# A change to a kernel

A Trainium2 kernel in raw Bass. Each change is traced through the code before it is run; then its result is given, and at the end why.

## The inputs

From the reference program:

~~~python
D_MODEL = 1024
BATCH = 1
SEQ = 256
DEPTH = 2
N_EVEN = (DEPTH + 1) // 2
N_ODD = DEPTH // 2
D_FF = 2816
N_MOD = 9
EPS = 1e-6
ATT_HEADS = 4
ATT_QK_DIM = 64
ATT_V_DIM = 2 * ATT_QK_DIM
QK_COLS = ATT_HEADS * 2 * ATT_QK_DIM
ATT_WIDTH = ATT_HEADS * ATT_V_DIM
Q_BLOCK = 128
POOL_WINDOWS = (2, 4, 8, 16)
POOL_GROUPS = len(POOL_WINDOWS)
POOL_WIDTH = D_MODEL // 2
POOL_GROUP_DIM = POOL_WIDTH // POOL_GROUPS
AB_IN_WIDTH = 2 * QK_COLS + ATT_WIDTH + POOL_WIDTH
MIX_WIDTH = ATT_WIDTH + POOL_WIDTH
CONV_WIDTH = D_MODEL
CONV_K = 3
DN_HEADS = 4
DN_HEAD_DIM = 128
DN_KEY_DIM = DN_HEADS * DN_HEAD_DIM
DN_VAL_DIM = DN_HEADS * DN_HEAD_DIM
DN_CONV = 4
DN_CHUNK = 64
CV_CHANNELS = 512
CV_KERNEL = 31
MLA_HEADS = 4
MLA_Q_LORA = 384
MLA_KV_LORA = 256
MLA_NOPE = 128
MLA_ROPE = 64
MLA_V = 128
ATTN_BLOCK = 128
ROPE_THETA = 10000.0
N_BRANCHES = 3
DEEPNORM_ALPHA = (2 * DEPTH) ** 0.25
DEEPNORM_BETA = (8 * DEPTH) ** -0.25
NORM_EPS = 1e-5
D_IN = sum(IN_SIZES)
def setup_inputs(seed=0):
    out = dict(first_inputs(seed))
    for name, value in second_inputs(seed + 1).items():
        if name != "x":
            out[name + "_2"] = value
    return out
def setup_inputs(seed=0):
    import zlib
    import numpy as np
    out = dict(_drawn_inputs(seed))
    spreads = {}
    factors = {'qk_norm_g': 3.956,
     'lambda_q1': 8.0,
     'lambda_q2': 2.885,
     'subln_g': 2.708,
     'b_gate_2': 8.0,
     'dn_a_log_2': 4.011,
     'dn_dt_bias_2': 3.927,
     'dn_norm_w_2': 8.0,
     'cv_glu_b_2': 8.0,
     'cv_dw_b_2': 8.0,
     'cv_ln_g_2': 8.0,
     'cv_ln_b_2': 8.0,
     'cv_b_pw2_2': 8.0,
     'mla_q_norm_w_2': 8.0,
     'mla_w_uq_2': 2.761,
     'mla_kv_norm_w_2': 8.0}
    for name, (base, spread) in spreads.items():
        noise = np.random.default_rng([zlib.crc32(name.encode()), seed]).standard_normal(out[name].shape)
        drawn = base * np.exp(spread * noise) if base else spread * noise
        out[name] = jnp.asarray(drawn.astype(out[name].dtype))
    for name, factor in factors.items():
        out[name] = (out[name] * factor).astype(out[name].dtype)
    return out
~~~

## The kernel

This version passes the check below. Parts that the changes do not touch are left out, as marked.

~~~python
import math
from contextlib import ExitStack
import concourse.bass as bass
from concourse import mybir
F32 = mybir.dt.float32
F32R = mybir.dt.float32r
BF16 = mybir.dt.bfloat16
I32 = mybir.dt.int32
ALU = mybir.AluOpType
ACT = mybir.ActivationFunctionType
AX = mybir.AxisListType.X
ds = bass.ds
P = 128
T = 256
TT = T // P
D = 1024
KT = D // P
DFF = 2816
PAIRS = DFF // 256
RING = 3
CH = 2048
HEADS = 4
# ... lines 23 to 47 left out
def block_kernel(nc, a, out):
    keep = ExitStack()
    with keep:
# ... lines 51 to 60 left out
        y_hi = sb("y_hi", [P, KT, T], F32R)
        y_lo = sb("y_lo", [P, KT, T], F32R)
# ... lines 63 to 96 left out
        cols1 = sb("cols1", [P, 58])
# ... lines 98 to 169 left out
        gate = carve(KT, T)
        stage, sig, ptmp = silu_g, shaped(hid[:], (2, T)), shaped(silu_g[:], (2, T))
        z_act, glu = shaped(flat(spare), (4, T)), shaped(flat(probs), (4, T))
# ... lines 173 to 194 left out
        raw_d, d_hi, d_lo = flat(work), flat(y_hi), flat(y_lo)
# ... lines 196 to 199 left out
        ps = keep.enter_context(nc.psum_tensor("ps", [P, 8, 512], F32))
# ... lines 201 to 243 left out
        evac = sem("evac")
        y_made = sem("y_made")
        y_hi_ready = sem("y_hi_ready")
        y_lo_ready = sem("y_lo_ready")
# ... lines 248 to 281 left out
        glu_ready = sem("glu_ready")
# ... lines 283 to 305 left out
        branch_free = sem("branch_free")
# ... lines 307 to 361 left out
        def score_at(it, heads):
            if heads == 2:
                return ps[:, 6 + it % 2, :].rearrange("p (j n) -> p j n", j=2)
            bank = 4 + it % 3
            return ps[:, bank:bank + 1, 0:T]
# ... lines 367 to 384 left out
        def pos(g):
            return g if g < 3 else g + 1 if g < 21 else g + 3
        def call_y(l, j):
            return 8 + 10 * l + j
        def call_e(l, j):
            return 8 + 29 * l + j
        CB_GATE, CB_GLU, CB_DW, CB_LNG, CB_LNB, CB_PW2, CB_QN, CB_KVN, CB_DN = 0, 24, 32, 36, 40, 44, 52, 55, 57
        block = keep.enter_context(nc.Block())
        @block.sync
        def _(sp):
# ... lines 395 to 399 left out
            def load(src, kt, wait=True):
                s = slot_free(wait)
                n = src.shape[-1]
                dst = raw[s][:, 0:kt * n].rearrange("p (k n) -> p k n", k=kt)
                if kt > 1:
                    sp.dma_start(dst[:, kt // 2:kt, :], src[:, kt // 2:kt, :]).then_inc(landed[s], 16)
                    sp.dma_start(dst[:, 0:kt // 2, :], src[:, 0:kt // 2, :]).then_inc(landed[s], 16)
                else:
                    sp.dma_start(dst[:, :, 0:n // 2], src[:, :, 0:n // 2]).then_inc(landed[s], 16)
                    sp.dma_start(dst[:, :, n // 2:n], src[:, :, n // 2:n]).then_inc(landed[s], 16)
# ... lines 410 to 430 left out
            def ffn_rest(wg, wu, wd, c, gains=None):
# ... lines 432 to 446 left out
                src = rows_of(wd, PAIRS - 1)
                dst = raw_d.rearrange("p (k n) -> p k n", k=2)
                sp.dma_start(dst[:, 0:1, :], src[:, 0:1, :]).then_inc(d_landed, 16)
                sp.dma_start(dst[:, 1:2, :], src[:, 1:2, :]).then_inc(d_landed, 16)
# ... lines 451 to 496 left out
            for lo_, hi_, src in rows:
                sp.dma_start(a_rows[lo_:hi_, :], src).then_inc(params_in, 16)
# ... lines 499 to 512 left out
            with sp.Fori(0, 2) as l:
# ... lines 514 to 529 left out
                def branch(name):
                    for j in range(2):
                        load(cols_of(lay(name, l), 512 * j, 512), 4)
# ... lines 533 to 538 left out
                branch("dn_w_o_2")
                gates(1)
                gates(2)
                branch("cv_w_pw2_2")
                branch("mla_w_o_2")
                sp.wait_ge(y_lo_ready, call_y(l, 4))
# ... lines 545 to 558 left out
        def _(pool):
# ... lines 560 to 563 left out
            def select_of(view, src, op, base, pattern, mult):
                g.affine_select(out=view, in_=src, compare_op=op, fill=0.0, base=base,
# ... lines 566 to 687 left out
            with pool.Fori(0, 2) as l:
                pool.wait_ge(h_ready, at_half(3 * l + 6, 1, 1))
                for name, r0, n in (("b_gate_2", CB_GATE, 24),
                                    ("cv_glu_b_2", CB_GLU, 8), ("cv_dw_b_2", CB_DW, 4), ("cv_ln_g_2", CB_LNG, 4),
                                    ("cv_ln_b_2", CB_LNB, 4), ("cv_b_pw2_2", CB_PW2, 8), ("mla_q_norm_w_2", CB_QN, 3),
# ... lines 693 to 702 left out
                pool.wait_ge(glu_ready, l * 2 + 2)
                for sh in range(TAPS):
# ... lines 705 to 709 left out
                    for t in (3,):
                        wcol = cols3[:, 4 * j + t:4 * j + t + 1]
                        if sh == 0:
                            g.tensor_tensor(conv[:, t, :], glu[:, t, :], bc(wcol, (P, T)), ALU.mult)
                            pool.drain()
                            g.tensor_scalar(conv[:, t, :], conv[:, t, :], cols1[:, CB_DW + t:CB_DW + t + 1], None, ALU.add)
                        else:
                            g.tensor_scalar(ptmp[:, 0, 0:T - sh], glu[:, t, 0:T - sh], wcol, None, ALU.mult)
# ... lines 718 to 727 left out
        def _(pe):
# ... lines 729 to 739 left out
            def cols_chunk(bank, vh, vl, kt=KT, n=256, waits=None, order=None, first=0, ms=None):
                s = take()
                h = w_hi[s][:, 0:kt * n].rearrange("p (k n) -> p k n", k=kt)
                lw = w_lo[s][:, 0:kt * n].rearrange("p (k n) -> p k n", k=kt)
                order = order or list(range(kt))
                for m in ms or range(n // P):
                    dst = ps[:, bank + m // 2, T * (m % 2):T * (m % 2) + T]
                    for i, k in enumerate(order):
                        if m == 0 and waits is not None:
                            waits(i)
                        last = split_mm(dst, h[:, k, m * P:m * P + P], lw[:, k, m * P:m * P + P],
                                        vh[:, first + k, :], vl[:, first + k, :], i == 0, i == kt - 1)
                if not ms or ms[-1] == n // P - 1:
                    used(last)
            def x_ready(c, t, half):
                pe.wait_ge(x_lo_ready, at_half(c, t, half))
            def turn_x(c, t, src):
                for half in range(2):
                    pe.wait_ge(h_ready, at_half(c, t, half))
                    for i in range(4):
                        k = 4 * half + i
                        last = pe.transpose(ps[:, 4 + 2 * t + half, i * P:i * P + P], src[:, t, k * P:k * P + P], ident[:])
# ... lines 762 to 771 left out
            def to_model(h, lw, vh, vl, t, first, final):
                n = len(vh)
                for k in range(n):
                    for b in range(2):
                        cols = slice(512 * b, 512 * b + 512)
                        last = split_mm(ps[:, 4 + 2 * t + b, :], vh[k], vl[k], h[:, k, cols], lw[:, k, cols],
                                        first and k == 0, final and k == n - 1)
# ... lines 779 to 782 left out
            def down(h, lw, t, first=False, final=False):
                return to_model(h, lw, [hid_hi[:, t, k, :] for k in range(2)], [hid_lo[:, t, k, :] for k in range(2)],
                                t, first, final)
# ... lines 786 to 805 left out
            def ffn(f, c, src, src_next, grp=None, params=None):
# ... lines 807 to 811 left out
                def pair(i, first=False, with_gates=False):
# ... lines 813 to 827 left out
                    down(*rows_in(s), 0, first)
                    used(down(*rows_in(s), 1, first))
# ... lines 830 to 834 left out
                turn_x(c, 1, src)
# ... lines 836 to 886 left out
            def mixer_start(c, src, n):
                repeat_last(20)
                turn_x(c, 1, src)
                repeat_last(n)
            def by_half(c):
                def waits(i):
                    if i % 4 == 0:
                        x_ready(c, 1, i // 4)
                return waits
            def out_rows(s, ks, t, first=False, final=False):
                xs = slice(t * P, t * P + P)
                return to_model(*rows_in(s, len(ks)), [y_hi[:, k, xs] for k in ks], [y_lo[:, k, xs] for k in ks],
                                t, first, final)
            def head_sums(tiles, src, bank, ready, value):
                pe.wait_ge(ready, value)
                for i in range(tiles):
                    for t in range(TT):
                        c = i * TT + t
                        last = pe.matmul(ps[:, bank, c:c + 1], src[:, i, t * P:t * P + P], ones[:, 0:1],
                                         start=True, stop=True)
                last.then_inc(hd_stats, 1)
            def head_rows(call, n, bank):
                pe.wait_ge(hd_diag, call + 1)
                for i in range(0, n, 4):
                    w = min(4, n - i)
                    last = pe.matmul(ps[:, bank + i // 4, 0:w * P], ones[:], diag[:, i:i + w, :], start=True, stop=True)
                last.then_inc(hd_rows, 1)
            def attention(item0, heads, score, v_tiles, first=None, fill=None, last_turn=None):
# ... lines 915 to 924 left out
                def turn(it):
                    pe.wait_ge(at_weights, item0 + (it + 1))
                    for kt in range(it // HEADS + 1):
                        last = pe.transpose(ps[:, 2, kt * P:kt * P + P], weights[:, kt * P:kt * P + P], ident[:])
                    last.then_inc(at_turned, 1)
                def values(it):
# ... lines 931 to 936 left out
                    for kt in range(b + 1):
                        last = pe.matmul(dst, v_tiles[:, kt, h * P:h * P + P], turned[:, kt, :],
                                         start=(kt == 0), stop=(kt == b))
# ... lines 940 to 942 left out
                if first:
                    first()
# ... lines 945 to 972 left out
            def mix_a0():
                def by_tokens(s, first_k, t, bank):
# ... lines 975 to 977 left out
                    for i in range(4):
                        k = first_k + i
                        last = split_mm(ps[:, bank, :], x_hi[:, k, xs], x_lo[:, k, xs], h[:, i, :], lw[:, i, :],
# ... lines 981 to 1015 left out
                for j in range(4):
                    pe.wait_ge(evac, j + 1)
                    cols_chunk(j % 2, x_hi, x_lo)
                    if j == 2:
                        pe.wait_ge(evac, 4)
                        head_squares(range(4))
                pe.wait_ge(evac, 6)
# ... lines 1023 to 1028 left out
                def score(h, j, b, dst):
                    if h >= 2:
                        pe.wait_ge(hd_scaled, 2)
                    elif h == 0:
# ... lines 1033 to 1039 left out
                def pool_sums():
                    pe.wait_ge(pooled, 1)
                    pe.wait_ge(evac, 8)
# ... lines 1043 to 1055 left out
                def fill(it):
# ... lines 1057 to 1059 left out
                    elif it == 5:
                        out_slots.append(take())
                        pe.wait_ge(y_lo_ready, 1)
                        pe.wait_ge(y_hi_ready, 2)
                        out_rows(out_slots[0], (4, 5), 0, first=True)
                        half_sums(0)
                    elif it == 6:
                        out_slots.append(take(1))
                        pe.wait_ge(y_lo_ready, 2)
# ... lines 1069 to 1078 left out
                def last_turn():
                    pe.wait_ge(at_probs, 8)
                    used(out_rows(out_slots[0], (4, 5), 1, first=True))
                attention(0, 2, score, v_tok, pool_sums, fill, last_turn)
                s1, s2 = out_slots[1], take(1)
                pe.wait_ge(y_lo_ready, 3)
# ... lines 1085 to 1090 left out
                pe.wait_ge(y_lo_ready, 4)
# ... lines 1092 to 1094 left out
            def mix_a1():
                def turn(j, first):
                    if not first:
                        pe.wait_ge(c_copied, j)
                    cols_chunk(0, x_hi, x_lo, waits=by_half(4) if first else None)
                    if not first:
                        pe.wait_ge(cx_read, j)
                    cols_chunk(1, x_hi, x_lo)
                    if not first:
                        pe.wait_ge(y_made, j + 2)
                    cols_chunk(2, x_hi, x_lo)
# ... lines 1106 to 1114 left out
                pe.wait_ge(y_lo_ready, 5)
                out_rows(s0, (0, 1), 0, first=True)
                used(out_rows(s0, (0, 1), 1, first=True))
                slots = [take(j) for j in range(2)]
                for j in range(2):
                    pe.wait_ge(y_lo_ready, 6 + j)
                    out_rows(slots[j], (2 * j + 2, 2 * j + 3), 0)
                slots.append(take(2))
                pe.wait_ge(y_lo_ready, 8)
# ... lines 1124 to 1135 left out
            def mix_b(l):
                evac0 = call_e(l, 0)
                def proj(g, n=256, waits=None):
                    if g >= 3:
                        pe.wait_ge(evac, evac0 + (g - 2))
                    cols_chunk(g % 3, x_hi, x_lo, n=n, waits=waits)
                for g in range(3):
                    proj(g, waits=by_half(border_b(l, 0)) if g == 0 else None)
# ... lines 1144 to 1202 left out
                pe.wait_ge(evac, evac0 + 15)
# ... lines 1204 to 1268 left out
                    pe.matmul(dst[:, P:T], s_state[:, h, :], q_dec[:, h, :], start=True, stop=False)
                    last = pe.matmul(dst[:, P:T], u_sb[:, 4 + h, :], qk_dec[:, 4 + h, :], start=False, stop=True)
                last.then_inc(o_mm, 1)
                head_rows(call_h(l, 1), 4, 3)
                proj(18)
                pe.wait_ge(hd_scaled, l + 3)
                head_sums(4, work, 3, hd_sq, sq_at(l, 1))
                proj(19)
                head_rows(call_h(l, 2), 8, 4)
                proj(20)
                pe.wait_ge(mla_w, l * 32 + 32)
                for h in range(HEADS):
                    for k in range(3):
# ... lines 1282 to 1297 stand in the diff
                                  low[:, k, :], start=(k == 0), stop=(k == 2))
                for h in range(HEADS):
                    for k in range(2):
                        last = pe.matmul(ps[:, 6 + h // 2, T * (h % 2):T * (h % 2) + T], ukv[:, k, 256 * h:256 * h + P],
                                         low[:, 3 + k, :], start=(k == 0), stop=(k == 1))
                last.then_inc(mla_mm, 1)
                proj(22)
                pe.wait_ge(mla_sb, l * 3 + 2)
                for i in range(2):
                    pe.matmul(ps[:, 4 + i, :], rot[:], q_rope[:, 2 * i:2 * i + 2, :], start=True, stop=True)
                pe.matmul(ps[:, 3, 0:T], rot[:], k_rope[:], start=True, stop=True).then_inc(rot_mm, 1)
                ukv_v = ukv[:].rearrange("p k (h n) -> p k h n", h=HEADS)
# ... lines 1310 to 1327 left out
                pe.wait_ge(evac, evac0 + 25)
                def score(h, j, b, dst):
                    pe.matmul(dst, q_nope[:, h, P * b:P * b + P], k_nope[:, h, 0:P * (b + 1)], start=True, stop=False,
                              skip_group_check=True)
                    pe.matmul(dst, q_rope[:, h, P * b:P * b + P], k_rope[:, 0:P * (b + 1)], start=False, stop=False,
                              skip_group_check=True)
                def first():
                    cols_chunk(7, x_hi, x_lo)
                def fill(it):
                    g, m = 26 + it // 2, it % 2
                    if it < 6:
                        if it == 0:
                            pe.wait_ge(cv_scaled, l * 2 + 2)
# ... lines 1341 to 1350 stand in the diff
                for j in range(2):
                    s = take()
                    out_rows(s, (j,), 0, first=j == 0)
                    used(out_rows(s, (j,), 1, first=j == 0))
                slots = [take()]
                y_pair(1)
                out_rows(slots[0], (2, 3), 0)
                slots.append(take(1))
                y_pair(2)
                out_rows(slots[1], (4, 5), 0)
                slots.append(take(2))
                y_pair(3)
# ... lines 1363 to 1381 left out
        def _(act):
# ... lines 1383 to 1396 left out
            def first_half():
                chunk_here()
                round_of(slice(0, chunk_cols(at.n) // 2))
            def second_half():
                n = chunk_cols(at.n)
                round_of(slice(n // 2, n)).then_inc(hi_ready, 1)
                at.n += 1
            def ahead(n):
                while at.n < min(n, limit[0]):
                    convert()
# ... lines 1407 to 1511 left out
            def y_round(count0, made, src, pair):
                act.wait_ge(y_made, made)
                f(y_hi[:, 2 * pair:2 * pair + 2, :], src[:, 2 * pair:2 * pair + 2, :], ACT.Copy)\
                    .then_inc(y_hi_ready, 1)
            def mix_a0(b):
# ... lines 1517 to 1520 left out
                for t in range(TT):
                    f(v_tok[:, t, :], ps[:, t, :], ACT.Copy).then_inc(evac, 1)
                for j in range(4):
                    ahead(b + j + 6)
                    chunk_done(b + j + 3)
                    src = ps[:, j % 2, :].rearrange("p (k n) -> p k n", k=2)
                    f(qk[:, 2 * j:2 * j + 2, :], src, ACT.Copy)
                    f(work[:, 2 * j:2 * j + 2, :], src, ACT.Square).then_inc(evac, 1)
                ahead(b + 10)
                chunk_done(b + 7)
                for t in range(TT):
                    f(u_tok[:, t, :], ps[:, 2 + t, :], ACT.Copy).then_inc(evac, 1)
                ahead(b + 11)
                def pool_out(i):
                    act.wait_ge(pool_mm, i // 2 + 1)
                    src = pooled_at(i)
                    col = a_cols[:, 49 + i:50 + i]
                    f(work[:, 4 + i, :], src, ACT.Copy, scale=col)
                    return f(y_hi[:, 4 + i, :], src, ACT.Copy, scale=col)
                def heads_out(t):
                    act.wait_ge(at_out, 4 * t + 4)
                    src = ps[:, t, :].rearrange("p (h n) -> p h n", h=HEADS)
                    f(heads_by_half[:, t, :, :], src, ACT.Copy)
                    f(work[:, 0:4, t * P:t * P + P], src, ACT.Square).then_inc(hd_sq, 1)
                def heads_round(t):
                    act.wait_ge(y_made, t + 1)
                    ts = slice(t * P, t * P + P)
                    f(y_hi[:, 0:4, ts], work[:, 0:4, ts], ACT.Copy).then_inc(y_hi_ready, 1)
                def between(it):
# ... lines 1550 to 1552 left out
                    elif it < 5:
# ... lines 1554 to 1558 left out
                    elif it == 6:
# ... lines 1560 to 1584 left out
            def mixer_end(e, c):
                ahead(e + 4)
                squared(c, 0)
                first_half()
                normed(c, 0)
                second_half()
# ... lines 1591 to 1614 left out
            def mix_b(l):
                n0 = B_MIX
                def bank(g):
                    return ps[:, g % 3, :]
                def arrived(g):
                    ahead(n0 + pos(g) + 3)
                    chunk_done(n0 + pos(g))
                def act_qkv(g):
                    act.wait_ge(conv_done, l * 6 + (g + 1))
                    pair = qkv[:, 2 * g:2 * g + 2, :]
                    last = f(pair, pair, ACT.Silu)
                    if g < 4:
                        act.drain()
                        last = f(work[:, 2 * g:2 * g + 2, :], pair, ACT.Square)
                    last.then_inc(qkv_act, 1)
                def gate_out(g):
# ... lines 1631 to 1637 stand in the diff
                        last = f((gate_b if br == 2 else gate)[:, m, :], src[:, T * i:T * i + T],
                                 ACT.Identity if br == 2 else ACT.Sigmoid,
                                 bias=cols1[:, CB_GATE + 8 * br + m:CB_GATE + 8 * br + m + 1])
                    last.then_inc(evac, 1)
                for g in range(6):
                    arrived(g)
                    if g:
                        act.wait_ge(conv_done, l * 6 + g)
                    f(stage[:], bank(g), ACT.Copy)
                    for i in range(2):
# ... lines 1648 to 1653 stand in the diff
                        chunk_done(n0 + 3)
                        f(k_rope[:], ps[0:64, 3, 0:T], ACT.Copy)
                        f(kr_ab, ps[0:KR_AB, 3, 0:T], ACT.Copy).then_inc(kr_out, 1)
                    if g == 3:
                        act.wait_ge(ab_mm, l + 1)
                        f(ab[:], ps[:, 3, T:T + TT * KR_AB].rearrange("p (t n) -> p t n", t=TT)[:, :, 64:KR_AB], ACT.Copy)\
                            .then_inc(ab_copied, 1)
                    if g == 4:
                        act.wait_ge(ab_in, l + 1)
                        f(gl[:, 2, :], gl[:, 1, :], ACT.Exp)
                        f(gl[:, 3, :].rearrange("p (t h) -> p t h", t=TT), ab[:, :, 4:8], ACT.Exp, scale=-1.0)
                        f(gl[:, 4, 0:4], head_par[:, 0, :], ACT.Exp).then_inc(ab_exp, 1)
                for g in (6, 7):
# ... lines 1667 to 1673 stand in the diff
                    if g == 11:
                        act.wait_ge(glu_ready, l * 2 + 1)
                    for i in range(2):
                        t = 2 * p + i
                        c = CB_GLU + 4 * gated + t
# ... lines 1679 to 1684 stand in the diff
                f(gl[:, 8, 4:8], gl[:, 11, 0:4], ACT.Exp)
# ... lines 1686 to 1691 stand in the diff
                for g in range(12, 17):
                    low_out(g)
                act.drain()
                f(work[:, 4:8, :], low[:, 0:4, :], ACT.Square)
                f(weights[:], low[:, 4, :], ACT.Square).then_inc(hd_sq, 1)
                def half_out(dst, bank, h, ready, done, value):
                    act.wait_ge(ready, value)
                    f(dst[:, 4 * h:4 * h + 4, :], ps[:, bank + h, :].rearrange("p (h n) -> p h n", n=P), ACT.Copy)\
                        .then_inc(done, 1)
                for s in range(1, LEVELS):
                    for h in range(2):
                        half_out(tmat, 4, h, t_mm, t_copied, l * HALVES + (2 * s - 1 + h))
# ... lines 1704 to 1710 stand in the diff
                gate_out(17)
                act.wait_ge(o_mm, l + 1)
                f(out_sb[:], two_banks(6), ACT.Copy)
                f(work[:, 0:4, :], two_banks(6), ACT.Square).then_inc(hd_sq, 1)
                gate_out(18)
                gate_out(19)
                for i in range(2):
                    y_round(0, 6 * l + (7 + i), work, i)
                gate_out(20)
                act.wait_ge(mla_mm, l * 3 + 1)
                f(q_rope[:], ps[0:64, 6:8, :].rearrange("p b (k n) -> p (b k) n", k=2), ACT.Copy).then_inc(mla_sb, 1)
                gate_out(21)
                act.wait_ge(mla_mm, l * 3 + 2)
                f(q_nope[:], two_banks(4), ACT.Copy)
                f(k_nope[:], two_banks(6), ACT.Copy).then_inc(mla_sb, 1)
                gate_out(22)
                act.wait_ge(mla_mm, l * 3 + 3)
                f(v_mla[:], ps[:, 6:8, :], ACT.Copy).then_inc(mla_sb, 1)
                act.wait_ge(cv_dve, l + 1)
                act.wait_ge(cv_pool, l + 1)
                f(work[:, 4:8, :], conv[:], ACT.Square).then_inc(hd_sq, 1)
                gate_out(23)
                gate_out(24)
                for i in range(2):
                    act.wait_ge(cv_scaled, l * 2 + (i + 1))
                    for t in (2 * i, 2 * i + 1):
                        f(work[:, 4 + t, :], conv[:, t, :], ACT.Silu, scale=cols1[:, CB_LNG + t:CB_LNG + t + 1],
                          bias=cols1[:, CB_LNB + t:CB_LNB + t + 1])
# ... lines 1739 to 1747 stand in the diff
                    src = ps[:, i, :].rearrange("p (k n) -> p k n", k=2)
                    f(work[:, 4 + 2 * i:6 + 2 * i, :], src, ACT.Copy)
                    f(y_hi[:, 4 + 2 * i:6 + 2 * i, :], src, ACT.Copy).then_inc(y_hi_ready, 1)
                ahead(n0 + 36)
                f(gate_b[:], gate_b[:], ACT.Sigmoid).then_inc(gate_sig, 1)
# ... lines 1753 to 1760 stand in the diff
                ahead(e + 7)
            assert at.n == limit[0]
            with act.Fori(0, 2) as l:
                at.turns = l * LAYER_TURNS
                at.n = B0 + EARLY
                limit[0] = B0 + EARLY + B_LAYER_CH
                ffn(l * 2 + 4, B0, lambda: rounded_x(3 * l + 6, 1), None, lambda: rounded_x(border_b(l, 0), 0))
                act.wait_ge(lay_cols, l + 1)
                ahead(B_MIX + 3)
                rounded_x(border_b(l, 0), 1)
                mix_b(l)
                ffn(l * 2 + 5, B_FFN[1], lambda: rounded_x(border_b(l, 1), 1), None,
                    lambda: rounded_x(border_b(l, 2), 0))
                assert at.n == limit[0]
        @block.vector
        def _(dve):
# ... lines 1777 to 1786 left out
            def first_half():
                dve.wait_ge(hi_ready, at.count() + 1)
                rest_of(slice(0, chunk_cols(at.n) // 2))
            def second_half():
                n = chunk_cols(at.n)
                rest_of(slice(n // 2, n)).then_inc(lo_ready, 1)
                at.n += 1
            def ahead(n):
                while at.n < min(n, limit[0]):
                    convert()
# ... lines 1797 to 1803 left out
            def mean_moments(bank, n, eps, done):
                v.tensor_scalar(small[:, 0:4], ps[:, bank, 0:4], 1.0 / n, None, ALU.mult)
# ... lines 1806 to 1845 left out
            def centred_x(n, t):
                v.scalar_tensor_tensor(out=xt[:, t, :], in0=xt[:, t, :], scalar=ALPHA, in1=acc(t),
                                       op0=ALU.mult, op1=ALU.add)
                dve.drain()
                for half in range(2):
                    v.bn_stats(parts[:, t, half, :], xt[:, t, 512 * half:512 * half + 512])
                dve.drain()
                v.bn_aggr(mean_var[:, t, :], parts[:, t, :, :])
                dve.drain()
                v.tensor_scalar(n_moment[:, t:t + 1], mean_var[:, t, 1:2], 0.0, B_EPS, ALU.max, ALU.add)\
                    .then_inc(moments, 1)
                dve.wait_ge(ln_rows, 32 * (n - 6) + 32)
                v.scalar_tensor_tensor(out=x_work[:, t, :], in0=xt[:, t, :], scalar=mean_var[:, t, 0:1],
                                       in1=gain_shift[:, 0, :], op0=ALU.subtract, op1=ALU.mult)
                dve.drain()
            def scaled_x(n, t):
                dve.wait_ge(rstd_ready, 2 * n + (t + 1))
                for half in range(2):
                    cols = slice(512 * half, 512 * half + 512)
                    v.scalar_tensor_tensor(out=xt[:, t, cols], in0=x_work[:, t, cols], scalar=n_rstd[:, t:t + 1],
                                           in1=gain_shift[:, 1, cols], op0=ALU.mult, op1=ALU.add).then_inc(h_ready, 1)
# ... lines 1867 to 1883 left out
            def ada(grp, n):
                gates = len(gate_blocks(grp))
                for at_ in range(ada_at[0], ada_at[0] + n):
# ... lines 1887 to 1893 left out
                    elif step == KT:
# ... lines 1895 to 2035 left out
            def y_rest(count, whole, pair):
                dve.wait_ge(y_hi_ready, count)
                sl = slice(2 * pair, 2 * pair + 2)
                lo_of(y_lo[:, sl, :], whole[:, sl, :], y_hi[:, sl, :]).then_inc(y_lo_ready, 1)
            def head_scales_begin(call, bank, n, inv, eps):
                dve.wait_ge(hd_stats, call + 1)
                v.tensor_scalar(moment[:, 0:n], ps[:, bank, 0:n], inv, eps, ALU.mult, ALU.add).then_inc(hd_moment, 1)
            def head_scales(call, bank, n, inv, eps, meanwhile=None):
                head_scales_begin(call, bank, n, inv, eps)
# ... lines 2045 to 2086 left out
            def border_a(c, f_no):
                def border(made, rest, n):
                    for t in range(TT):
# ... lines 2090 to 2099 left out
                        else:
                            first_half()
                            square_moment(c, 1)
                            dve.wait_ge(rstd_ready, 2 * c + 2)
                            second_half()
# ... lines 2105 to 2115 left out
            def mixer_end(e, c, rows=None, rest=None):
# ... lines 2117 to 2127 left out
                first_half()
                square_moment(c, 1)
                dve.wait_ge(rstd_ready, 2 * c + 2)
                second_half()
# ... lines 2132 to 2134 left out
            def mix_a0(b):
# ... lines 2136 to 2147 left out
                def scaled(dst, src, gain, rows):
                    return v.scalar_tensor_tensor(out=dst, in0=src, scalar=gain, in1=rows, op0=ALU.mult, op1=ALU.mult)
# ... lines 2150 to 2171 left out
                def heads_rest(t):
                    ts = slice(t * P, t * P + P)
                    dve.wait_ge(y_hi_ready, t + 3)
                    lo_of(y_lo[:, 0:4, ts], work[:, 0:4, ts], y_hi[:, 0:4, ts]).then_inc(y_lo_ready, 1)
                def between(it):
                    if it in (0, 1):
                        ahead(b + 10 + it)
                    elif it == 3:
                        y_rest(1, work, 2)
                    elif it == 5:
                        y_rest(2, work, 3)
                        heads_moment(0)
                    elif it == 6:
                        heads_diag(0)
                    elif it == 7:
# ... lines 2187 to 2216 left out
            def mix_a1(b):
                for j in range(4):
# ... lines 2219 to 2246 left out
                    elif j == 3:
# ... lines 2248 to 2259 left out
            def mix_b(l):
                n0 = B_MIX
                def evacuated(g):
                    dve.wait_ge(evac, call_e(l, g + 1))
# ... lines 2264 to 2292 left out
                def taps(n):
                    for sh in range(tap_at[0], tap_at[0] + n):
                        j = TAPS - 1 - sh
                        for t in (0, 1, 2):
                            wcol = cols3[:, 4 * j + t:4 * j + t + 1]
                            if sh == 0:
                                v.tensor_scalar(conv[:, t, :], glu[:, t, :], wcol, cols1[:, CB_DW + t:CB_DW + t + 1],
                                                ALU.mult, ALU.add)
                            else:
                                v.scalar_tensor_tensor(out=conv[:, t, sh:T], in0=glu[:, t, 0:T - sh], scalar=wcol,
# ... lines 2303 to 2308 left out
                for g in range(6):
                    ahead(n0 + pos(g) + 3)
                    evacuated(g)
# ... lines 2312 to 2346 left out
                ahead(n0 + 13)
                evacuated(9)
                v.tensor_tensor(glu[:, 0:2, :], glu[:, 0:2, :], sig[:], ALU.mult).then_inc(glu_ready, 1)
                ahead(n0 + 14)
                dve.wait_ge(g_mm, l + 1)
                v.tensor_copy(gcol[:], ps[:, 3, 64:72])
                dve.drain()
                for c in range(2):
                    v.tensor_tensor(emat[:, 4 * c:4 * c + 4, :], ps[:, 4 + c, :].rearrange("p (h n) -> p h n", n=P),
                                    bc(gcol[:, 4 * c:4 * c + 4].unsqueeze(2), (P, 4, P)), ALU.subtract)
                v.tensor_tensor(gl[:, 11, 0:4], ps[:, 4, :].rearrange("p (h n) -> p h n", n=P)[:, :, P - 1],
                                gcol[:, 0:4], ALU.subtract)
# ... lines 2359 to 2370 stand in the diff
                for c in range(2):
                    cs = slice(4 * c, 4 * c + 4)
                    v.tensor_tensor(amat[:, cs, :], emat[:, cs, :], ps[:, 4 + c, :].rearrange("p (h n) -> p h n", n=P), ALU.mult)
# ... lines 2374 to 2386 stand in the diff
                    v.tensor_tensor(k_tok[:, c, :].rearrange("p (h n) -> p h n", n=P),
                                    ps[:, 4 + c, :].rearrange("p (h n) -> p h n", n=P),
                                    bc(col.unsqueeze(2), (P, 4, P)), ALU.mult)
                    last = v.tensor_tensor(v_beta[:, c, :].rearrange("p (h n) -> p h n", n=P),
# ... lines 2391 to 2410 stand in the diff
                v.tensor_scalar(moment[:, 2:4], ps[:, 3, 2:4], 1.0 / 256, B_EPS, ALU.mult, ALU.add).then_inc(hd_moment, 1)
                taps(4)
                dve.wait_ge(s_mm, l + 1)
                v.tensor_copy(s_state[:], ps[:, 7, :].rearrange("p (h n) -> p h n", n=P)).then_inc(s_ready, 1)
                taps(1)
                dve.wait_ge(ws_mm, l + 1)
                v.tensor_tensor(u_sb[:, 4:8, :], u_sb[:, 4:8, :], ps[:, 4, :].rearrange("p (h n) -> p h n", n=P), ALU.subtract)\
                    .then_inc(v_new, 1)
# ... lines 2419 to 2431 stand in the diff
                taps(1)
                dve.wait_ge(hd_rows, call_h(l, 2) + 1)
                for i in range(2):
                    sl = slice(2 * i, 2 * i + 2)
                    v.scalar_tensor_tensor(out=work[:, sl, :], in0=out_sb[:, sl, :], scalar=cols1[:, CB_DN:CB_DN + 1],
                                           in1=ps[:, 4 + i, :].rearrange("p (k n) -> p k n", k=2),
                                           op0=ALU.mult, op1=ALU.mult)
                    dve.drain()
                    v.tensor_tensor(work[:, sl, :], work[:, sl, :], z_act[:, sl, :], ALU.mult).then_inc(y_made, 1)
                for i in range(2):
                    y_rest(call_y(l, i + 1), work, i)
                ahead(n0 + 25)
# ... lines 2444 to 2447 left out
                for i in range(4):
                    last = v.tensor_tensor(merged[:, 2 * i:2 * i + 2, :], gate[:, 2 * i:2 * i + 2, :],
                                           ps[:, 4 + i, :].rearrange("p (k n) -> p k n", k=2), ALU.mult)
                last.then_inc(branch_free, 1)
# ... lines 2452 to 2467 left out
                ahead(n0 + 30)
                dve.wait_ge(hd_rstd, call_h(l, 3) + 1)
                mean_scales()
                make_diag(4, hd_diag)
                dve.wait_ge(hd_rows, call_h(l, 3) + 1)
                for i in range(2):
                    pair = conv[:, 2 * i:2 * i + 2, :]
                    v.tensor_tensor(pair, pair, bc(ps[:, 3, 0:T].unsqueeze(1), (P, 2, T)), ALU.mult)
                    dve.drain()
                    v.tensor_tensor(pair, pair, bc(ps[:, 3, T:2 * T].unsqueeze(1), (P, 2, T)), ALU.add)\
                        .then_inc(cv_scaled, 1)
                def between(it):
# ... lines 2480 to 2487 stand in the diff
                    y_rest(call_y(l, 5 + i), work, 2 + i)
# ... lines 2489 to 2496 stand in the diff
                ahead(n0 + 37)
                dve.wait_ge(gate_sig, l + 1)
                for i in range(5):
                    if i == 0:
                        chunk_done(n0 + 34)
                    elif i == 2:
                        ahead(n0 + 38)
                        chunk_done(n0 + 35)
                    elif i == 3:
                        ahead(n0 + 39)
                    if i < 4:
                        sl = slice(2 * i, 2 * i + 2)
                        v.tensor_tensor(gate_b[:, sl, :], gate_b[:, sl, :], ps[:, i, :].rearrange("p (k n) -> p k n", k=2),
# ... lines 2510 to 2515 stand in the diff
                n = call_n(l, 1)
                dve.wait_ge(acc_ready, acc_count_b(l, 1, 0))
                centred_x(n, 0)
# ... lines 2519 to 2528 stand in the diff
                at.n = B0 + EARLY
                limit[0] = B0 + EARLY + B_LAYER_CH
                def columns():
                    dve.wait_ge(lay_turned, l + 1)
                    v.tensor_copy(cols1[:], ps[:, 3, 0:58])
                    v.tensor_copy(cols2[:], ps[:, 3, 128:176])
                    v.tensor_copy(cols3[:], ps[:, 3, 256:380])
                    dve.drain().then_inc(lay_cols, 1)
                def ln_border(l, j):
                    def border(made, rest, n):
                        ahead(n + 1)
                        for t in range(TT):
                            dve.wait_ge(acc_ready, acc_count_b(l, j, t))
                            centred_x(call_n(l, j), t)
                            if t == 0:
                                made()
                            scaled_x(call_n(l, j), t)
# ... lines 2546 to 2572 left out
~~~

## The check

Each version is built for the chip and then run in the instruction-level simulator with its race detector on. The run must end, and the outputs must be finite and agree with the reference within bounds. A version can fail by a data race, a semaphore race, a deadlock, NaN or inf, wrong values, a read of memory that it has not written, or a refusal by the build. The simulator fills memory that was never written with NaN and refuses most reads of bytes that still belong to an earlier tile.

## Change 1, to the kernel above

~~~diff
--- before.py
+++ after.py
@@ -1282,16 +1282,17 @@
                         last = pe.matmul(ps[0:64, 6 + h // 2, T * (h % 2):T * (h % 2) + T],
                                          uq[:, k, 192 * h + P:192 * h + 192], low[:, k, :], start=(k == 0), stop=(k == 2))
                 last.then_inc(mla_mm, 1)
+                def branch_part(j, first, bank, ms=None, waits=True):
+                    cols_chunk(bank, y_hi, y_lo, kt=4, n=512, first=first, ms=ms,
+                               waits=(lambda i: pe.wait_ge(y_lo_ready, call_y(l, 2 * j) + i // 2 + 1)) if waits else None)
                 def branch(j, first, bank, second=None):
                     for c in range(2):
                         if c and second:
                             second()
-                        cols_chunk(bank + 2 * c, y_hi, y_lo, kt=4, n=512, first=first,
-                                   waits=(lambda i: pe.wait_ge(y_lo_ready, call_y(l, 2 * j) + i // 2 + 1))
-                                   if c == 0 else None)
+                        branch_part(j, first, bank + 2 * c, waits=c == 0)
                 branch(0, 0, 4, lambda: pe.wait_ge(mla_sb, l * 3 + 1))
                 proj(21)
-                pe.wait_ge(branch_free, l + 1)
+                pe.wait_ge(branch_free, 2 * l + 1)
                 for h in range(HEADS):
                     for k in range(3):
                         pe.matmul(ps[:, 4 + h // 2, T * (h % 2):T * (h % 2) + T], uq[:, k, 192 * h:192 * h + P],
@@ -1341,10 +1342,15 @@
                         elif m == 0:
                             pe.wait_ge(evac, evac0 + (g - 1))
                         cols_chunk(3 if g % 2 == 0 else 7, x_hi, x_lo, ms=(m,))
+                    elif it == 6:
+                        pe.wait_ge(evac, evac0 + 28)
+                        branch_part(1, 0, 7, (0, 1))
+                    else:
+                        pe.wait_ge(evac, evac0 + 29)
+                        branch_part(1, 0, 2, (2, 3), False)
                 attention(l * 8 + 8, 1, score, v_mla, first, fill)
-                pe.wait_ge(evac, evac0 + 29)
-                branch(1, 0, 4)
-                branch(2, 4, 0)
+                branch_part(1, 0, 4, waits=False)
+                branch(2, 4, 0, lambda: pe.wait_ge(branch_free, 2 * l + 2))
                 def y_pair(i):
                     pe.wait_ge(y_lo_ready, call_y(l, 6) + (i + 1))
                 y_pair(0)
@@ -1631,7 +1637,7 @@
                     arrived(g)
                     br, j = (g - 17) // 4, (g - 17) % 4
                     if br == 1 and j == 0:
-                        act.wait_ge(branch_free, l + 1)
+                        act.wait_ge(branch_free, 2 * l + 1)
                     src = ps[:, 3 if g % 2 == 0 else 7, :] if br == 2 else bank(g)
                     for i in range(2):
                         m = 2 * j + i
@@ -1648,6 +1654,7 @@
                         t = 2 * g + i
                         last = f(qkv[:, t, :], bank(g)[:, T * i:T * i + T], ACT.Copy, scale=cols2[:, 36 + t:37 + t])
                     last.then_inc(evac, 1)
+                    ahead(n0 + pos(g) + 4)
                     act_qkv(g)
                     if g == 2:
                         ahead(n0 + 6)
@@ -1667,7 +1674,7 @@
                     arrived(g)
                     f(z_act[:, 2 * (g - 6):2 * (g - 6) + 2, :], bank(g).rearrange("p (k n) -> p k n", k=2), ACT.Silu)\
                         .then_inc(evac, 1)
-                for g in range(8, 12):
+                def glu_out(g):
                     arrived(g)
                     p = (g - 8) // 2
                     gated = g % 2
@@ -1679,6 +1686,8 @@
                         last = f(sig[:, i, :] if gated else glu[:, t, :], bank(g)[:, T * i:T * i + T],
                                  ACT.Sigmoid if gated else ACT.Identity, bias=cols1[:, c:c + 1])
                     last.then_inc(evac, 1)
+                for g in range(8, 11):
+                    glu_out(g)
                 act.wait_ge(dec_in, l + 1)
                 f(emat[:], emat[:], ACT.Exp)
                 f(gl[:, 8, 0:4], gcol[:, 4:8], ACT.Exp)
@@ -1686,6 +1695,7 @@
                 f(q_dec[:], ps[:, 5, :].rearrange("p (h n) -> p h n", h=HEADS), ACT.Exp)
                 f(tmat[:], ps[:, 6:8, :].rearrange("p b (h n) -> p (b h) n", n=P), ACT.Copy, scale=-1.0)\
                     .then_inc(dec_exp, 1)
+                glu_out(11)
                 def low_out(g):
                     arrived(g)
                     f(low[:, g - 12, :], bank(g)[:, 0:T], ACT.Copy).then_inc(evac, 1)
@@ -1704,7 +1714,10 @@
                     for h in range(2):
                         half_out(emat, 2, h, e_mm, e_copied, l * HALVES + (2 * s - 1 + h))
                     if s == 1:
-                        ahead(n0 + 21)
+                        ahead(n0 + 20)
+                        first_half()
+                    elif s == 2:
+                        second_half()
                 act.wait_ge(u_mm, l + 1)
                 f(u_sb[:], ps[:, 4:6, :].rearrange("p b (h n) -> p (b h) n", n=P), ACT.Copy)
                 f(wt[:], ps[:, 6, :].rearrange("p (h n) -> p h n", n=P), ACT.Copy).then_inc(u_copied, 1)
@@ -1739,9 +1752,11 @@
                     act.drain()
                     f(y_hi[:, 2 * i:2 * i + 2, :], work[:, 4 + 2 * i:6 + 2 * i, :], ACT.Copy).then_inc(y_hi_ready, 1)
                 def between(it):
-                    if it in (0, 1, 3, 5):
-                        gate_out((25, 26, None, 27, None, 28)[it])
-                    elif it == 6:
+                    if it in (0, 1, 3, 6):
+                        gate_out((25, 26, None, 27, None, None, 28)[it])
+                    elif it == 5:
+                        ahead(n0 + 34)
+                    elif it == 7:
                         ahead(n0 + 35)
                 attention(l * 8 + 8, 1, 192 ** -0.5, between)
                 for i in range(2):
@@ -1753,8 +1768,8 @@
                 e = n0 + 36
                 ahead(e + 2)
                 for i in range(4):
-                    if i == 2:
-                        ahead(e + 3)
+                    if i >= 2:
+                        ahead(e + i + 1)
                     y_round(0, 6 * l + (9 + i), merged, i)
                 ahead(e + 6)
                 rounded_x(border_b(l, 1), 0)
@@ -2359,12 +2374,12 @@
                 dve.drain()
                 v.tensor_scalar(emat[:], emat[:], 0.0, None, ALU.min).then_inc(dec_in, 1)
                 ahead(n0 + 15)
-                evacuated(11)
-                v.tensor_tensor(glu[:, 2:4, :], glu[:, 2:4, :], sig[:], ALU.mult).then_inc(glu_ready, 1)
                 dve.wait_ge(dec_exp, l + 1)
                 v.tensor_tensor(emat[:], emat[:], bc(tri[:].unsqueeze(1), (P, 8, P)), ALU.mult)
                 v.tensor_tensor(q_dec[:], q_dec[:], qkv[:, 0:4, P:T], ALU.mult)
                 v.tensor_tensor(gl[:, 7, 0:4], gl[:, 10, 4:8], gl[:, 8, 0:4], ALU.mult)
+                evacuated(11)
+                v.tensor_tensor(glu[:, 2:4, :], glu[:, 2:4, :], sig[:], ALU.mult).then_inc(glu_ready, 1)
                 ahead(n0 + 16)
                 dve.drain()
                 dve.wait_ge(kk_mm, l + 1)
@@ -2374,13 +2389,13 @@
                     v.tensor_tensor(qk_dec[:, cs, :], emat[:, cs, :], ps[:, 6 + c, :].rearrange("p (h n) -> p h n", n=P), ALU.mult)
                 dve.drain()
                 v.tensor_tensor(amat[:], amat[:], tmat[:], ALU.mult).then_inc(a_ready, 1)
+                ahead(n0 + 18)
                 dve.drain()
                 level(0)
                 dve.drain()
                 v.tensor_tensor(emat[:], bmat[:], bc(ident[:].unsqueeze(1), (P, 8, P)), ALU.add).then_inc(e_first, 1)
                 dve.drain()
                 level(1).then_inc(b_ready, 1)
-                ahead(n0 + 18)
                 dve.wait_ge(tok_mm, l + 1)
                 for c in range(2):
                     col = gl[:, 8, 4:8] if c == 0 else gl[:, 7, 0:4]
@@ -2391,20 +2406,21 @@
                                            ps[:, 6 + c, :].rearrange("p (h n) -> p h n", n=P),
                                            bc(gl[:, 10, 4 * c:4 * c + 4].unsqueeze(2), (P, 4, P)), ALU.mult)
                 last.then_inc(tok_done, 1)
-                ahead(n0 + 20)
+                ahead(n0 + 19)
                 def d_out(value):
                     for h in range(2):
                         dve.wait_ge(d_mm, value + h)
                         v.tensor_copy(dmat[:, 4 * h:4 * h + 4, :], ps[:, 6 + h, :].rearrange("p (h n) -> p h n", n=P))\
                             .then_inc(d_copied, 1)
                 d_out(l * HALVES + 1)
+                ahead(n0 + 20)
                 for s in range(1, LEVELS):
                     if s + 1 < LEVELS:
                         dve.wait_ge(t_mm, l * HALVES + 2 * s)
                         level(s + 1).then_inc(b_ready, 1)
                         d_out(l * HALVES + (2 * s + 1))
                     taps(1)
-                    if s == 1:
+                    if s == 3:
                         ahead(n0 + 21)
                 dve.wait_ge(hd_stats, call_h(l, 1) + 1)
                 v.tensor_scalar(moment[:, 0:2], ps[:, 3, 0:2], 1.0 / 384, B_EPS, ALU.mult, ALU.add)
@@ -2419,13 +2435,13 @@
                 dve.wait_ge(hd_rstd, call_h(l, 1) + 1)
                 make_diag(4, hd_diag)
                 taps(2)
-                ahead(n0 + 22)
                 dve.wait_ge(hd_rows, call_h(l, 1) + 1)
                 for i in range(5):
                     r = 0 if i < 3 else T
                     last = v.scalar_tensor_tensor(out=low[:, i, :], in0=low[:, i, :], scalar=cols1[:, CB_QN + i:CB_QN + i + 1],
                                                   in1=ps[:, 3, r:r + T], op0=ALU.mult, op1=ALU.mult)
                 last.then_inc(hd_scaled, 1)
+                ahead(n0 + 22)
                 taps(2)
                 head_scales(call_h(l, 2), 3, 8, 1.0 / P, B_EPS, lambda: ahead(n0 + 23))
                 make_diag(8, hd_diag)
@@ -2480,8 +2496,8 @@
                     if it < 0:
                         for i in range(2):
                             y_rest(call_y(l, 3 + i), work[:, 4:8, :], i)
-                    elif it in (1, 2, 4, 5):
-                        ahead(n0 + (None, 31, 32, None, 33, 34)[it])
+                    elif it in (1, 2, 4):
+                        ahead(n0 + (None, 31, 32, None, 33)[it])
                 attention(l * 8 + 8, 1, 192 ** -0.5, between)
                 ahead(n0 + 35)
                 for i in range(2):
@@ -2489,8 +2505,10 @@
                 ahead(n0 + 36)
                 chunk_done(n0 + 33)
                 for m in range(KT):
-                    v.scalar_tensor_tensor(out=gate[:, m, :], in0=ps[:, 4 + m // 2, T * (m % 2):T * (m % 2) + T], scalar=cols1[:, CB_PW2 + m:CB_PW2 + m + 1],
-                                           in1=gate[:, m, :], op0=ALU.add, op1=ALU.mult)
+                    src = ps[:, (7, 3, 4, 5)[m // 2], T * (m % 2):T * (m % 2) + T]
+                    last = v.scalar_tensor_tensor(out=gate[:, m, :], in0=src, scalar=cols1[:, CB_PW2 + m:CB_PW2 + m + 1],
+                                                  in1=gate[:, m, :], op0=ALU.add, op1=ALU.mult)
+                last.then_inc(branch_free, 1)
                 dve.drain()
                 v.tensor_tensor(merged[:], merged[:], gate[:], ALU.add)
                 dve.drain()
@@ -2510,6 +2528,8 @@
                                         ALU.mult)
                         dve.drain()
                         v.tensor_tensor(merged[:, sl, :], merged[:, sl, :], gate_b[:, sl, :], ALU.add).then_inc(y_made, 1)
+                    if i == 4:
+                        ahead(n0 + 40)
                     if i:
                         y_rest(call_y(l, 6 + i), merged, i - 1)
                 ahead(n0 + 41)
@@ -2519,10 +2539,10 @@
                 scaled_x(n, 0)
                 ahead(n0 + 42)
                 x_lo_b(border_b(l, 1), 0)
+                centred_x(n, 1)
+                scaled_x(n, 1)
                 ahead(n0 + 43)
                 chunk_done(n0 + 40)
-                centred_x(n, 1)
-                scaled_x(n, 1)
             assert at.n == limit[0]
             with dve.Fori(0, 2) as l:
                 at.turns = l * LAYER_TURNS
~~~

### Trace

1. The diff in order.
   - PE: new `branch_part`, and `branch` rewritten on top of it. The `branch_free` target becomes 2l+1.
   - PE attention `fill`: branch 1 chunk 0 goes to banks 7 and 3. Chunk 1 goes to banks 4 and 5 after attention. Branch 2 gains a second wait, `branch_free` 2l+2.
   - ACT: `gate_out` target 2l+1, `ahead(n0 + pos(g) + 4)` before `act_qkv`, `glu_out(11)` after `dec_exp`, chunk 20 split over s=1 and s=2, gate 28 moved to item 6, `ahead(n0+34)` at item 5, `ahead(n0+35)` moved from item 6 to item 7, and `ahead(e+4)` at i=3.
   - DVE: glu product after `dec_exp`, several `ahead` calls moved, PW2 reads from banks 7, 3, 4, 5 plus a `branch_free` increment, and `ahead(n0+40)` at i=4.
   - DVE end: `centred_x(n, 1)` and `scaled_x(n, 1)` now precede `ahead(n0+43)` and `chunk_done(n0+40)`.

2. Chunk bookkeeping of the split branch. With `ms` given, `cols_chunk` calls `used(last)` only if `ms[-1] == n // P - 1`. With n=512 that is 3. The call with ms (0,1) takes chunk n0+32 without releasing it, and ms (2,3) releases it. The gate chunks already use ms=(0,) then (1,) with the same pairing. The third call has ms None and uses chunk 33.

3. Banks. `dst` is `bank + m // 2`. For m=0,1 with bank 7 it is 7. For m=2,3 with bank 2 it is 3. Chunk 33 with bank 4 gives 4 and 5. DVE reads `(7, 3, 4, 5)[m // 2]` for m=0..7, which matches tile for tile. No bank 8 is formed.

4. Do banks 7 and 3 collide inside attention? Scores with one head use `4 + it % 3`, so 4, 5, 6. Transposes use bank 2, and outputs go to banks 0 and 1. Gates 25 and 27 use bank 7, while 26 and 28 use bank 3. `evac0 + 28` means gate 27 was read and `evac0 + 29` means gate 28 was read. Both waits precede the new writes. Bank 3's older reader is covered by `cv_scaled` at fill 0. This closes.

5. Can fill 7 hang on gate 28? ACT reads gate 28 in `between(6)`. It needs chunk n0+31, which PE finishes in fill 5, and `ahead(n0+34)`, which reuses the slot of chunk 30, finished in fill 3. In mix_a0, fill(6) waits for `y_lo_ready` 2, produced in DVE `between(5)`, so a fill waiting on the previous item's between is a shape the passing code holds for DVE. The attention loop is left out, so ACT's exact position cannot be printed.

6. Conversions for fill 6. Chunk 32 is rounded on ACT by gate 27 (`ahead` to 30+3=33). DVE's low half comes at item 4 by `ahead(n0+33)`. The y inputs come from DVE `y_rest` at it<0. Chunk 33 is needed only after attention, where DVE does `ahead(n0+35)`. No cycle appears.

7. After attention, chunk 33 writes banks 4 and 5, whose last scores are items 6 and 7. Their readers precede the weights that the values wait for. Branch 2's second half writes banks 2 and 3. Bank 3 still holds branch 1, so `branch_free` 2l+2 is essential. DVE increments once for branch 0 and once after PW2, giving 1,2 for l=0 and 3,4 for l=1. ACT and PE both wait 2l+1 for the first. The increments come from one engine in order. PW2 needs chunk 33 and DVE `ahead(n0+36)`, whose slot was freed by chunk 32 in fill 7. It does not need chunk 35 consumed.

8. Final rows. ACT at i=2 does `ahead(39)`, needing chunk 35. At i=3 it does `ahead(40)`, needing chunk 36. Chunk 36 needs only y pair 0, whose low half DVE makes at i=1. ACT pair 0 was already rounded at i=0. DVE at i=4 needs the high half of chunk 39, which ACT makes before `y_round` 3. No cycle. Out rows write banks 4 to 7, already released through `branch_free`.

9. Early `ahead` on ACT. At g=3, pos is 4 and `ahead(8)` makes chunk 7, replacing chunk 4, which `arrived(3)` waited for. At g=0, chunk 3 replaces chunk 0. At g=5, chunk 9 replaces chunk 6. DVE had converted the raw chunk before that conv. Closed.

10. `glu_out(11)` after `dec_exp`. DVE releases `dec_in` before `ahead(n0+15)`, whose chunk 14 high half now comes after `dec_exp` on ACT. ACT needs only `dec_in` and earlier matmuls, so it proceeds. The `glu_ready` wait of 2l+1 remains inside `glu_out`. DVE waits for `evacuated(11)` before the product.

11. Chunk 20 split. `low_out(16)` leaves at.n at n0+20, so `ahead(n0+20)` adds nothing. `first_half` at s=1 and `second_half` at s=2 complete it, and DVE asks for it at s=3. `ahead(n0+18)` moved before `level(0)`: it needs chunk 14 consumed. `a_ready` is already incremented. PE's order around `e_first` is left out, and no printed line makes chunk 14 wait for it.

12. End of mix_b. `centred_x(n, 1)` reads `acc(1)` in PSUM and has no `acc_ready` wait. The wait `chunk_done(n0+40)`, for the last t=1 rows, now follows it. Does anything else order that read? `ahead(n0+42)` needs only chunk 38. `x_lo_b(border_b(l, 1), 0)` stands before the read. The rounding of x for t=0 needs PE's `turn_x` for t=0, and `ffn` itself opens with `turn_x(c, 1, src)`, so the t=0 turn is issued at the end of mix_b. The Trainium skill's TensorE page says MATMULs complete in program order. If the t=1 rows are issued before that turn, the low half of t=0 implies that they are done. PE's closing lines are left out, so this ordering is inferred rather than printed.

13. Does the moved LN starve anyone? ACT after `rounded_x` of t=0 does `ahead(e+7)`, needing chunk 39 consumed, and shows no wait on DVE's t=1 step. No cycle appears.

14. Weighing. Bank 3, shared by branches 1 and 2, is closed by `pe.wait_ge(branch_free, 2 * l + 2)`. The riskiest access is the read of `acc(1)`, ordered by the transposed t=0 tile behind `x_lo_b` and no longer by an explicit wait. If the unseen PE order differs, a data race there is the first failure. The forecast is a pass with real doubt on that read.

Verdict before the run: it passes the check (chance of passing: 62 in 100).

### Result

The version failed with a data race.

~~~text
PsumBankConflict: PSUM bank conflict (core 0): DVE READ(ps) and the earlier PE WRITE(ps) both use PSUM bank 6, partitions 0-31, and nothing orders them: the earlier instruction is PE instruction #7634 and engine DVE is only synchronized with PE instructions through #7625.
Prior Instruction I-7954 :  PE Matmult out=[dt.float32@ps_set+3072:[[4096, 128], [1, 512]]] in=[dt.float32r@w_hi0_set+1024:[[2048, 128], [1, 512]], dt.float32r@y_lo_set+1920:[[2048, 128], [1, 128]]] start_tensor_calc=False stop_tensor_calc=True tile_size=(128, 128) tile_position=(0, 0) 
Current Instruction I-12587 : DVE TensorScalarPtr out=[dt.float32@xt_set+1024:[[2048, 128], [1, 1024]]] in=[dt.float32@xt_set+1024:[[2048, 128], [1, 1024]], 1.4142135623730951, dt.float32@ps_set+3072:[[4096, 128], [1, 1024]]] op0=AluOpType.mult reverse0=False op1=AluOpType.add reverse1=False apply_transpose=False is_tensor_scalar_addr=False is_scalar_tensor_tensor=True is_tensor_tensor_scan=False negate_second_output=False 
~~~

## Trying a fix

Step 12 found it: DVE's `centred_x(n, 1)` (I-12587) reads bank 6 while synchronized only through PE #7625, before the last t=1 matmul, #7634. The repair must supply completion of chunk n0+40 before that read; moving only `chunk_done(n0 + 40)` restores this and keeps LN ahead of the last conversion.

~~~diff
--- before.py
+++ after.py
@@ -2540,8 +2540,8 @@
                 ahead(n0 + 42)
                 x_lo_b(border_b(l, 1), 0)
+                chunk_done(n0 + 40)
                 centred_x(n, 1)
                 scaled_x(n, 1)
                 ahead(n0 + 43)
-                chunk_done(n0 + 40)
             assert at.n == limit[0]
             with dve.Fori(0, 2) as l:
~~~

The wait again stands between the last t=1 rows and both reads of `acc(1)`, as in the passing kernel. Chunk n0+40 already has its low half from before `ahead(n0 + 42)`, so finishing it should not need chunk n0+42, and no new cycle appears. The conversion count is unchanged. The main risk is a later fault that the race stopped the run from reaching, since PE and ACT schedules also changed. Chance of passing: 88 in 100.

The patched version passed the check.

The run confirms that the moved wait cures the race and deadlocks nothing; the patched version was not run on a chip. It gives up only the LN's overlap with chunk n0+40, and LN still precedes `ahead(n0 + 43)`. #7634 is not "the last t=1 matmul": it ends bank 6, and `for b in range(2)` puts bank 7 after it. "both reads of `acc(1)`" is one read over both banks. The other hunks passed only together. The body of `chunk_done` is left out: that it waits for PE to finish the chunk is read from its use, and the passing run agrees with that reading.

## Why change 1 failed

The rule is in the message: two engines on one PSUM bank and one 32-partition quadrant of it conflict unless something orders them. The Trainium skill's PSUM page says why: an overlap raises `PSUM_COLLISION` and returns wrong data. A chip would be exposed too, and an early read there could also take a partial sum. Before the change, `chunk_done(n0 + 40)` stood between the last t=1 rows and the read.

The trace in hindsight. Step 12 went wrong. It found the pair and the lost wait, then closed it with "the low half of t=0 implies that they are done". That rests on the t=1 rows being issued before the t=0 turn, which no printed line states. The message refutes the conclusion: `x_lo_b` stands before the read, yet DVE is ordered only through #7625, short of #7634. In-order completion on PE helps only for instructions issued before the one waited on.

The printed code spoke against the guess. The kernel carried an explicit `chunk_done(n0 + 40)` directly before `centred_x(n, 1)`, `ln_border` waits for `acc_ready` at each t, and the step itself counted `ahead(n0 + 42)` as reaching only chunk 38. Nothing printed between the t=0 wait and the read waits for chunk n0+40.

Step 14 called this access the riskiest and still forecast a pass, against step 12's own statement that the wait now follows the read. The bank and chunk counts of steps 2 to 4, 8 and 13 hold, and the patched version passes with those hunks in place.

To carry over. When a change moves a PSUM read above a completion wait, list which matmuls each wait still before it covers. A later-stage result such as a transposed half tile orders the read through PE's in-order completion only if those matmuls were issued before it, so look for the lines that show that order.
